# A change to a kernel

A Trainium2 kernel in raw Bass. Each change is traced through the code before it is run; then its result is given, and at the end why.

## The inputs

From the reference program:

~~~python
D_MODEL = 1024
BATCH = 1
SEQ = 256
DEPTH = 2
CHUNK = 64
Q_BLOCK = 128
HEAD_DIM = 64
EPS = 1e-6
NEG_INF = -1e30
A_HEADS = 8
A_KV_HEADS = 2
A_GROUP = A_HEADS // A_KV_HEADS
A_WINDOW = 128
A_WIN_CHUNKS = A_WINDOW // CHUNK
B_HEADS = 8
IDX_HEADS = 8
IDX_DIM = 32
TOPK_MAX = 256
C_HEADS = 8
C_Q_LORA = 384
C_KV_LORA = 256
C_NOPE = 64
C_ROPE = 32
C_V = 64
ROPE_BASE = 10000.0
NUM_BUCKETS = 32
MAX_DISTANCE = 128
N_BRANCH = 3
BRANCH_W = A_HEADS * HEAD_DIM
XA_HEADS = 4
XA_HEAD_DIM = D_MODEL // XA_HEADS
N_MEM = 256
D_FF = 3584
N_EXPERTS = 8
TOP_K_EXPERTS = 2
IN_SPLITS = (A_HEADS * HEAD_DIM, A_KV_HEADS * HEAD_DIM, A_KV_HEADS * HEAD_DIM,
             B_HEADS * HEAD_DIM, HEAD_DIM, HEAD_DIM,
             IDX_HEADS * IDX_DIM, IDX_DIM, IDX_HEADS,
             C_Q_LORA, C_KV_LORA, C_ROPE,
             N_BRANCH * D_MODEL)
IN_COLS = sum(IN_SPLITS)
kernel_name = "chunk_causal_hybrid_gated_mixers_moe"
~~~

The reference program's inputs, by name, type and shape:

~~~text
x: float32 [1, 256, 1024]
mem: float32 [1, 256, 1024]
rel_bias: float32 [32, 16]
norm_mix: float32 [2, 1024]
w_in: float32 [2, 1024, 5448]
sinks: float32 [2, 8]
mla_q_norm: float32 [2, 384]
mla_kv_norm: float32 [2, 256]
mla_w_uq: float32 [2, 384, 768]
mla_w_ukv: float32 [2, 256, 1024]
w_branch: float32 [2, 3, 512, 1024]
w_out: float32 [2, 1024, 1024]
norm_xa: float32 [2, 1024]
norm_mem: float32 [2, 1024]
xa_wq: float32 [2, 1024, 1024]
xa_wkv: float32 [2, 1024, 2048]
xa_wo: float32 [2, 1024, 1024]
norm_ffn: float32 [2, 1024]
ffn_w_gu: float32 [1, 1024, 7168]
ffn_w_down: float32 [1, 3584, 1024]
moe_w_router: float32 [1, 1024, 8]
moe_b_router: float32 [1, 8]
moe_w_gu: float32 [1, 8, 1024, 7168]
moe_w_down: float32 [1, 8, 3584, 1024]
final_norm: float32 [1024]
~~~

## The kernel

This version passes the check below. Parts that the changes do not touch are left out, as marked.

~~~python
from contextlib import ExitStack, contextmanager
import numpy as np
import concourse.bass as bass
from concourse import mybir
F32 = mybir.dt.float32
F32R = mybir.dt.float32r
I32 = mybir.dt.int32
ALU = mybir.AluOpType
ACT = mybir.ActivationFunctionType
AX = mybir.AxisListType
P = 128
S = 256
NT = S // P
D = 1024
KD = D // P
DEPTH = 2
# ... lines 17 to 20 left out
A_H, A_KV = 8, 2
# ... lines 22 to 26 left out
F = 3584
E = 8
BUCKETS = 32
# ... lines 30 to 35 left out
RAW = 2048
PIECE_SLOTS = 4
PIECE = 1024
UNITS = F // 512 * 6
PIECES = 2 * UNITS
C_IDENT, C_IOTA, C_TRI, C_ONES = 0, 128, 256, 384
C_COS, C_SIN, C_FLIP, N_CONST = 512, 544, 576, 704
def constants():
# ... lines 44 to 55 left out
    half, exact = BUCKETS // 2, BUCKETS // 4
# ... lines 57 to 61 left out
    onehot = (np.arange(BUCKETS)[:, None] == bucket[None, :]).astype(np.float32)
    return c, onehot
class Tally:
    def __init__(self, nc, ctx, known):
        self.nc, self.ctx, self.known = nc, ctx, known
        self.total, self.steps, self.per_trip = {}, {}, {}
# ... lines 68 to 72 left out
        self.total[s] = 0
        self.names[s] = name
        return s
    def mark(self, sem, *step, by=1):
        self.total[sem] += by
        self.last = (self.names[sem], self.total[sem], self.loop)
        if step:
            self.steps[step] = self.last
        return by
    def same(self, *step):
        self.steps[step] = self.last
# ... lines 84 to 86 left out
    def at(self, *step):
        if self.known is None:
            return 1
        name, value, loop = self.known[0][step]
        if loop is None or loop != self.loop:
            return value
        return self.i * self.known[1][(loop, name)] + value
    @contextmanager
    def perhaps(self):
        after = dict(self.total)
        yield
        self.total = after
# ... lines 99 to 111 left out
        before = dict(self.total)
# ... lines 113 to 117 left out
        for sem in self.total:
# ... lines 119 to 136 left out
        self.unit0, self.piece0 = unit0, piece0
        self.end = piece0 + len(self.pieces)
def plan(w):
    blocks, units, pieces, order = {}, [], [], []
# ... lines 141 to 177 left out
def mixer_stream(gu, down):
    out = []
    J = F // 512
# ... lines 181 to 192 left out
def trunk(nc, a, out, consts, onehot, known):
    with ExitStack() as ctx:
        tally = Tally(nc, ctx, known)
        mark, same, now, at, previous, final = tally.mark, tally.same, tally.now, tally.at, tally.previous, tally.final
        blocks, units, pieces, order, segments = plan(a)
# ... lines 198 to 207 left out
        hT_hi = place("hT_hi", [P, KD, S], F32R)
        hT_lo = place("hT_lo", [P, KD, S], F32R)
# ... lines 210 to 217 left out
        cst = place("cst", [P, N_CONST])
        lora_gain = place("lora_gain", [P, C_QL + C_KVL])
        stats = place("stats", [P, 96])
        sstats = place("sstats", [P, 5, NT, 4, 8])
        sinks = place("sinks", [P, DEPTH, 2, A_H])
# ... lines 223 to 252 left out
        merged = place("merged", [P, NT, D], offset=region + 56 * K1 + 512)
        gate = place("gate", [P, NT, D], offset=region + 64 * K1 + 512)
        gain = [place(f"gain{i}", [P, D], offset=region + 64 * K1 + 512 + 4 * K1 * i) for i in range(2)]
# ... lines 256 to 260 left out
        onehot_sb = place("onehot_sb", [BUCKETS, 384], offset=region)
        table_sb = place("table_sb", [BUCKETS, 16], offset=region + 2 * K1)
# ... lines 263 to 277 left out
        hid = place("hid", [P, 2, 512], offset=region + 15 * K1)
        sil = place("sil", [P, NT, 512], offset=region + 31 * K1)
        hidT_hi = place("hidT_hi", [P, 2, 4, P], F32R, offset=region + 19 * K1)
        hidT_lo = place("hidT_lo", [P, 2, 4, P], F32R, offset=region + 23 * K1)
# ... lines 282 to 292 left out
        sem = tally.semaphore
        raw_loaded = [sem(f"raw{i}_loaded") for i in range(RAW_SLOTS)]
        gain_loaded = [sem(f"gain{i}_loaded") for i in range(2)]
        bank_full = [sem(f"bank{b}_full") for b in range(8)]
        act_freed = [sem(f"bank{b}_freed_by_act") for b in range(8)]
        dve_freed = [sem(f"bank{b}_freed_by_dve") for b in range(8)]
# ... lines 299 to 302 left out
        consts_loaded = sem("consts_loaded")
        exp_ready = sem("exp_ready")
        expert_step = sem("expert_step")
        high_copied = sem("high_copied")
# ... lines 307 to 318 left out
        norm_ready = sem("norm_ready")
        out_stored = sem("out_stored")
        piece_used = sem("piece_used")
# ... lines 322 to 328 left out
        sinks_loaded = sem("sinks_loaded")
        squares_ready = sem("squares_ready")
        table_loaded = sem("table_loaded")
# ... lines 332 to 338 stand in the diff
        ident = cst[:, C_IDENT:C_IDENT + P]
        def heads(ap, n):
            return ap.rearrange("p (h k) -> p h k", h=n)
        def load_unit(sp, n, src, size, l_base=None, m=None):
            slot = n % RAW_SLOTS
            if n >= RAW_SLOTS:
                if m is None:
                    sp.wait_ge(low_ready, last_piece[n - RAW_SLOTS] + 1)
                else:
                    sp.wait_ge(low_ready, now(low_ready, l_base + 2 * (m - RAW_SLOTS) + 2))
            sp.dma_start(raw[:, slot, 0:size].rearrange("p (k n) -> p k n", k=src.shape[1]), src).then_inc(
                raw_loaded[slot], mark(raw_loaded[slot], "raw", n, by=16))
# ... lines 351 to 357 left out
        class Splitter:
            def __init__(self, eng, high):
                self.eng, self.high, self.next = eng, high, 0
            def one(self, p, unit, off, size):
                slot, ps = unit % RAW_SLOTS, p % PIECE_SLOTS
                src = raw[:, slot, off:off + size]
# ... lines 364 to 379 left out
            def dense(self, p, n):
                for q in range(p, p + n):
                    self.one(q, U0 + (q - P0) // 2, PIECE * ((q - P0) % 2), PIECE)
            def through(self, l, name, b, ahead=0):
                self.to(min(blocks[(l, name, b)].end + ahead, self.limit(l)))
            def upto(self, l, name, b, k):
                self.to(min(blocks[(l, name, b)].piece0 + k + 2, self.limit(l)))
# ... lines 387 to 457 left out
        J = F // 512
        def fill(pe, b, reader):
            if tally.total[b, "act"]:
                pe.wait_ge(act_freed[b], now(act_freed[b], tally.total[b, "act"]))
            if tally.total[b, "dve"]:
                pe.wait_ge(dve_freed[b], now(dve_freed[b], tally.total[b, "dve"]))
            tally.total[b, reader] += 1
        MIXERS = {
            "experts": (1, segments[1][0], segments[1][1], E, 0),
            "experts2": (1, segments[1][0] + UNITS * E, segments[1][1] + PIECES * E, E, 1),
        }
        U0, P0 = segments[0][:2]
        HALF_SQ = 84
# ... lines 471 to 477 stand in the diff
                    fill(pe, t, "dve")
# ... lines 479 to 495 stand in the diff
                pe.wait_ge(low_ready, at("low", p))
                for hi, lo, c, b, st, en in jobs:
# ... lines 498 to 535 stand in the diff
                    sp_.one(q, U0 + (q - P0) // 2, PIECE * ((q - P0) % 2), PIECE)
            def silu(g, free):
                act.wait_ge(piece_used, at(g, "G"))
                act.wait_ge(rstd_ready, at(0, "ffn", "rstd"))
                for t in range(NT):
                    if free:
                        act.wait_ge(dve_freed[2 + t], free[t])
                    act.activation(sil[:, t], bank[t][:, :], ACT.Silu, scale=rstd(0, "ffn", t)).then_inc(act_freed[t], mark(act_freed[t], g, "silu", t))
            def high_hidden(g):
                for t in range(NT):
                    act.wait_ge(bank_full[t], at(g, "hid", t))
# ... lines 547 to 551 left out
            with tally.trips(act, "dense", J - 1):
# ... lines 553 to 560 left out
        def dense_dve(dve, sp_):
# ... lines 562 to 568 left out
                    dve.scalar_tensor_tensor(hid[:, t], bank[2 + t][:, :], rstd(0, "ffn", t), sil[:, t], ALU.mult, ALU.mult).then_inc(
                        dve_freed[2 + t], mark(dve_freed[2 + t], g, "act", t))
            def low_hidden(g):
                for t in range(NT):
                    dve.wait_ge(high_copied, at("hi", g, "hid", t))
                    dve.tensor_tensor(hidT_lo[:, t], heads(bank[t][:, :], 4), hidT_hi[:, t].bitcast(F32),
                                      ALU.subtract).then_inc(dve_freed[t], mark(dve_freed[t], "lo", g, "hid", t))
            pieces(P0 + 2, 6)
            times_up("dense first")
            with tally.trips(dve, "dense", J - 1):
                pieces(P0 + 8, 8)
                low_hidden("dense")
                pieces(P0 + 16, 2)
                times_up("dense")
                pieces(P0 + 18, 2)
# ... lines 584 to 599 stand in the diff
                pe.wait_ge(norm_ready, at(1, "ffn", "normed", 1))
            for half in range(2):
                b = 7 - half
                fill(pe, b, "dve")
                for i in range(4):
                    for t in range(NT):
                        ins = pe.matmul(bank[b][:, i * P:(i + 1) * P], h[:, t, (4 * half + i) * P:(4 * half + i + 1) * P],
                                        pick[:, t], start=t == 0, stop=t == NT - 1)
                ins.then_inc(bank_full[b], mark(bank_full[b], g, "gather", which, half))
# ... lines 609 to 622 left out
        def mixer_pe(pe, g):
# ... lines 624 to 631 left out
            with tally.trips(pe, g, trips):
                q = [0]
                def piece(acts, k_of, outs, first, last):
                    p = p0 + q[0]
                    q[0] += 1
                    pe.wait_ge(high_ready, at("high", p))
                    hi, lo = acts
                    for c in range(PIECE // 512):
                        k = k_of(c)
                        wh = whi[:, p % PIECE_SLOTS, 512 * c:512 * c + 512]
                        o = bank[outs[c]][:, :]
                        pe.matmul(o, hi[:, k], wh, start=first and (c == 0 or outs[0] != outs[1]), stop=False)
                        pe.matmul(o, lo[:, k], wh, start=False, stop=False)
                    pe.wait_ge(low_ready, at("low", p))
                    for c in range(PIECE // 512):
                        wl = wlo[:, p % PIECE_SLOTS, 512 * c:512 * c + 512]
                        en = last and (c == 1 or outs[0] != outs[1])
                        ins = pe.matmul(bank[outs[c]][:, :], hi[:, k_of(c)], wl, start=False, stop=en)
                        if en and c == 0:
                            ins.then_inc(bank_full[4], mark(bank_full[4], g, "out0"))
                    ins.then_inc(piece_used, mark(piece_used, "used", p))
                def columns(name, j, b):
                    fill(pe, b, "act" if name == "G" else "dve")
                    for i in range(4):
                        piece((xg_hi, xg_lo), lambda c: 2 * i + c, (b, b), i == 0, i == 3)
                    same(g, name, j)
                def down(j):
                    pe.wait_ge(dve_freed[HID_BANK[j]], at("lo", g, "hid", j))
                    if j == 0:
                        fill(pe, 4, "act")
                        fill(pe, 5, "dve")
                    for i in range(4):
                        piece((hidT_hi[:, j % 2], hidT_lo[:, j % 2]), lambda c: i, (4, 5), j == 0 and i == 0, j == J - 1 and i == 3)
# ... lines 665 to 738 left out
        def mixer_dve(dve, sp_, g):
# ... lines 740 to 758 left out
            def add_back(which):
                for t in range(NT):
                    for nb in range(2):
                        b = BACK[t][nb]
                        dve.wait_ge(bank_full[b], at(g, "back", which, t, nb))
                        cs = slice(512 * nb, 512 * nb + 512)
# ... lines 765 to 811 left out
        def route(dve):
# ... lines 813 to 815 left out
                dve.scalar_tensor_tensor(rt[:, 0, t], bank[7][:, t * E:(t + 1) * E], rstd(1, "ffn", t), r_bias[:, :],
                                         ALU.mult, ALU.add).then_inc(*((dve_freed[7], mark(dve_freed[7], "logits")) if t else
                                                                       (vector_step, mark(vector_step))))
# ... lines 819 to 875 left out
            for rnd in range(2):
                dve.tensor_scalar(tab[:, rnd, 0:E, 0:2].rearrange("p e t -> p t e"), rt[:, 10], -float(P * rnd), None, ALU.add).then_inc(
# ... lines 878 to 881 left out
                dve.wait_ge(vector_step, tally.total[vector_step])
            dve.tensor_scalar(more[:, :], rs[:, 10:11], P + 0.5, None, ALU.is_gt).then_inc(more_known, mark(more_known, "more"))
# ... lines 884 to 894 stand in the diff
                while units[n] is not None:
                    src, k0, ku, col, width = units[n]
# ... lines 897 to 906 stand in the diff
                for m in range(2):
                    load_unit(sp, n + m, view[:, bass.ds(k + 2 * m, 2), :], RAW, base, None if base is None else m0 + m)
            def expert_trip(g, expert):
                l, u0, p0, trips, rnd = MIXERS[g]
                stream = mixer_stream(a["moe_w_gu"][0], a["moe_w_down"][0])
                for m, (_, _, _, src, row, ku, col, width) in enumerate(stream):
# ... lines 913 to 923 stand in the diff
                expert_trip("experts", i)
            def store_out(g):
                for t in range(NT):
                    sp.wait_ge(y_normed, at(g, "fin", "y", t))
                    sp.dma_start(out.rearrange("b (t p) d -> p (b t) d", p=P)[:, t:t + 1, :], y_out[:, t:t + 1, :]).then_inc(
                        out_stored, mark(out_stored, g, "out_stored", t, by=16))
            sp.wait_ge(more_known, at("more"))
            again = sp.value_load(more[0:1, 0:1], min_val=0, max_val=1)
            store_out("experts")
            with tally.perhaps(), sp.If(again > 0):
                sp.wait_ge(out_stored, at("experts", "out_stored", 1))
# ... lines 935 to 941 left out
        def _(pool):
            pool.dma_start(sinks[:, :, 0, :], a["sinks"].partition_broadcast(P)).then_inc(
                sinks_loaded, mark(sinks_loaded, "sinks", by=16))
            pool.memset(stats[:, 95:96], -0.5).then_inc(pool_step, mark(pool_step, "half"))
            pool.wait_ge(pool_step, at("half"))
            def load_gain(i, key, src):
                pool.dma_start(gain[i][:, :], src.partition_broadcast(P)).then_inc(
                    gain_loaded[i], mark(gain_loaded[i], *key, by=16))
            def power(key, cols):
                pool.wait_ge(mean_ready, at(*key, "ms"))
                c0, n = cols
                pool.tensor_tensor(stats[:, c0 + 2 * n:c0 + 3 * n], stats[:, c0 + n:c0 + 2 * n],
# ... lines 954 to 960 stand in the diff
            pool.memset(biasA[0:64, :, 0:64], NEG).then_inc(pool_step, mark(pool_step, "maskA0"))
# ... lines 962 to 1062 left out
        def _(act):
# ... lines 1064 to 1067 left out
            def half_square(l, q, t):
                cs = slice(512 * q, 512 * q + 512)
                act.activation(merged[:, t, cs], x[:, t, cs], ACT.Square, accum_out=half_sq(l, q, t)).then_inc(
                    squares_ready, mark(squares_ready, l, "ffn", "half", q, t))
            def norm_sums(l, name, src, junk):
                c0, n = cols(l, name)
                if tally.total[squares_ready]:
                    act.wait_ge(squares_ready, tally.total[squares_ready])
                for t in range(NT):
                    square((l, name, "ssq", t), src[:, t, :], junk[:, t, :], c0 + t)
# ... lines 1078 to 1081 left out
            def to_high(l, name, hi, halves=(0, 1)):
                for q in halves:
                    for t in range(NT):
                        transposed_high((l, name, t, q), hi, 4 * q, t, 4 + 2 * t + q)
# ... lines 1086 to 1112 left out
            def weighed_high(l, m, t):
                act.wait_ge(bank_full[PV_BANK[t]], at(l, m, "pv", t))
                if t == 0 and m != "A":
                    act.wait_ge(piece_used, at("lin", l, "YA" if m == "B" else "YB", 1, 1))
                act.activation(oT_hi[:, :, t * P:(t + 1) * P], heads(bank[PV_BANK[t]][:, :], 4), ACT.Copy).then_inc(
                    high_copied, mark(high_copied, l, m, "oT_hi", t))
# ... lines 1119 to 1121 left out
            def relu(l, t):
                for r in range(4):
# ... lines 1124 to 1146 stand in the diff
                evac(l, "PA", 1, 0, lambda b: pa1(b, 0))
                if l == 0:
# ... lines 1149 to 1275 left out
                sp_.upto(l, "XO", 1, 0)
                if tally.total[squares_ready]:
                    act.wait_ge(squares_ready, tally.total[squares_ready])
                for t in range(NT):
                    act.wait_ge(dve_freed[lin_bank(l, "XO", 0, t)], at("merge", l, "XO", 0, t))
                    half_square(l, 0, t)
# ... lines 1282 to 1289 stand in the diff
                to_high(l, "T3", hT_hi, (1,))
                if l:
# ... lines 1292 to 1315 left out
        def _(pe):
            def linear(l, name, b, hi, lo, *turned, first=0, last=None):
                blk = blocks[(l, name, b)]
                w_ = blk.width
                outs = [bank[lin_bank(l, name, b, t)][:, 0:w_] for t in range(NT)]
                if first == 0:
                    for t in range(NT):
                        fill(pe, lin_bank(l, name, b, t),
                             "act" if name[0] == "G" else "dve" if name in BOTH_DVE else ("act", "dve")[t])
                for n_, (u, off, k0, kp) in list(enumerate(blk.pieces))[first:last]:
                    p = blk.piece0 + n_
                    pe.wait_ge(high_ready, at("high", p))
                    for t in range(NT):
                        if turned and k0 % 4 == 0:
                            pe.wait_ge(high_copied, at("hi", l, *turned, t, k0 // 4))
                        for kk in range(kp):
                            pe.matmul(outs[t], hi[:, k0 + kk, t * P:(t + 1) * P], whi[:, p % PIECE_SLOTS, kk * w_:(kk + 1) * w_],
                                      start=k0 + kk == 0, stop=False)
                    for t in range(NT):
                        if turned and k0 % 4 == 0:
                            pe.wait_ge(dve_freed[4 + 2 * t + k0 // 4], at("lo", l, *turned, t, k0 // 4))
                        for kk in range(kp):
                            pe.matmul(outs[t], lo[:, k0 + kk, t * P:(t + 1) * P], whi[:, p % PIECE_SLOTS, kk * w_:(kk + 1) * w_],
                                      start=False, stop=False)
                    pe.wait_ge(low_ready, at("low", p))
                    for kk in range(kp):
                        k = k0 + kk
                        wl = wlo[:, p % PIECE_SLOTS, kk * w_:(kk + 1) * w_]
                        for t in range(NT):
                            ts = slice(t * P, (t + 1) * P)
                            ins = pe.matmul(outs[t], hi[:, k, ts], wl, start=False, stop=k == blk.kt - 1)
                            if k == blk.kt - 1 and t == 0:
                                ins.then_inc(
                                    bank_full[lin_bank(l, name, b, 0)], mark(bank_full[lin_bank(l, name, b, 0)], "lin", l, name, b, 0))
                    ins.then_inc(piece_used, mark(piece_used, "used", p))
                if last in (None, len(blk.pieces)):
                    same("lin", l, name, b, 1)
# ... lines 1353 to 1357 left out
            def turn_all(l, name, src, sem, step, halves=(0, 1)):
                for q in halves:
                    for t in range(NT):
                        pe.wait_ge(sem, at(*step(q, t)))
                        turn([(src[:, t, (4 * q + i) * P:(4 * q + i + 1) * P], P, i * P) for i in range(4)],
                             4 + 2 * t + q, "dve", l, name, t, q)
# ... lines 1364 to 1380 left out
            def weigh(l, m, t, v_of, groups):
# ... lines 1382 to 1392 left out
                ins.then_inc(bank_full[b], mark(bank_full[b], l, m, "pv", t))
# ... lines 1394 to 1400 left out
                    ins.then_inc(bank_full[4 + r], mark(bank_full[4 + r], l, "IB", t, r))
            pe.wait_ge(table_loaded, at("table"))
# ... lines 1403 to 1420 stand in the diff
                for i, (b, _, _) in enumerate(TA(l)):
                    if i < 2:
# ... lines 1423 to 1577 left out
                def weigh_x(t, q):
# ... lines 1579 to 1590 left out
                    ins.then_inc(bank_full[b], mark(bank_full[b], l, "X", "pv", t, q))
                linear(l, "XV", 1, mT_hi, mT_lo, last=2)
                turn_xprobs(0)
                linear(l, "XV", 1, mT_hi, mT_lo, first=2, last=3)
                turn_xprobs(1)
# ... lines 1596 to 1605 stand in the diff
                if l:
                    def router(hi, lo, k, st, en):
                        return pe.matmul(bank[0][0:E, 0:S], hi[:, k], lo[:, k], start=st, stop=en)
                    pe.wait_ge(router_low, at("r_lo"))
                    fill(pe, 0, "act")
                    for q in range(2):
                        if q:
                            turn_all(l, "T3", h, norm_ready, lambda q, t: (l, "ffn", "h", q, t), (1,))
                        for t in range(NT):
                            pe.wait_ge(high_copied, at("hi", l, "T3", t, q))
# ... lines 1616 to 1630 left out
                    tri, ones = cst[:, C_TRI:C_TRI + P], cst[:, C_ONES:C_ONES + P]
# ... lines 1632 to 1634 left out
                    pe.matmul(bank[6][:, 16:24], ones, rt[:, 5, 0], start=True, stop=False)
                    pe.matmul(bank[6][:, 16:24], ones, rt[:, 5, 1], start=False, stop=True).then_inc(
# ... lines 1637 to 1643 stand in the diff
                mixer_pe(pe, "experts2")
            pe.drain()
        @block.vector
        def _(dve):
# ... lines 1648 to 1672 left out
            def times_gain(l, name, q, t):
                cs = slice(512 * q, 512 * q + 512)
                if name == "XO":
                    dve.wait_ge(dve_freed[lin_bank(l, "XO", q, t)], at("merge", l, "XO", q, t))
                dve.tensor_tensor(h[:, t, cs], x[:, t, cs], gain[0][:, cs], ALU.mult).then_inc(
                    norm_ready, mark(norm_ready, l, "ffn" if name == "XO" else name, "h", q, t))
# ... lines 1679 to 1684 left out
            def to_low(l, name, hi, lo, halves=(0, 1)):
                for q in halves:
                    for t in range(NT):
                        transposed_low((l, name, t, q), hi, lo, 4 * q, t, 4 + 2 * t + q)
# ... lines 1689 to 1693 left out
                    ins = dve.tensor_scalar(dst, src, rstd(l, "mix", t), None, ALU.mult) if name in FROM_X else dve.tensor_copy(dst, src)
                    if i == len(ps) - 1:
                        ins.then_inc(dve_freed[bk], mark(dve_freed[bk], "evac", l, name, b, t))
            def scaled_scores(l, m, t, heads_of, buf, bias, scale):
                nk = NK[t]
                j0 = S - nk
                for b, hs in heads_of:
# ... lines 1701 to 1707 left out
                    src = heads(bank[b][:, 0:n * nk], n)
# ... lines 1709 to 1755 left out
            def merge(l, name, b, t, first):
# ... lines 1757 to 1759 left out
                cs = slice(512 * b, 512 * b + 512)
# ... lines 1761 to 1763 left out
                else:
                    dve.tensor_tensor(gate[:, t, cs], bank[bk][:, 0:512], gate[:, t, cs], ALU.mult).then_inc(
                        dve_freed[bk], mark(dve_freed[bk], "gated", l, name, b, t))
                    dve.wait_ge(dve_freed[bk], at("gated", l, name, b, t))
                    dve.tensor_tensor(merged[:, t, cs], merged[:, t, cs], gate[:, t, cs], ALU.add).then_inc(
                        merged_ready, mark(merged_ready, "merge", l, name, b, t))
            def add_to_x(l, name, b, t):
                bk = lin_bank(l, name, b, t)
                dve.wait_ge(summed(l, name, b, t), at("lin", l, name, b, t))
# ... lines 1773 to 1781 stand in the diff
                for n_, hh in enumerate([r + 4 * g for r in range(4) for g in range(2)]):
                    r, g = hh % 4, hh // 4
                    if g == 0:
                        dve.wait_ge(relu_ready, at(l, "relu", t, r))
                    src = bank[4 + r][:, g * nk:(g + 1) * nk]
# ... lines 1787 to 1799 left out
            def topk(l, t, name, b, k):
# ... lines 1801 to 1807 left out
                        sp_.toward(l, name, b, k)
                dve.tensor_scalar(sc, sc, 0.5 * TAKEN, NEG, ALU.is_gt, ALU.mult).then_inc(
# ... lines 1810 to 1822 stand in the diff
                evac(l, "PA", 0, 1, lambda b: [(tokAB[:, 1, 0:512], b[:, 0:512], 1.0)])
                evac(l, "PA", 1, 1, lambda b: pa1(b, 1))
# ... lines 1825 to 1828 left out
                                        heads(bank[4 + j][:, :], 2)).then_inc(dve_freed[4 + j], mark(dve_freed[4 + j], "biasB", j))
                sp_.upto(l, "PB", 0, 1)
# ... lines 1831 to 1836 stand in the diff
                sp_.upto(l, "PB", 1, 2)
                scaled_scores(l, "A", 1, pair_banks(1), smA[1], biasA, HD ** -0.5)
                sp_.upto(l, "PC", 0, 0)
                evac(l, "PB", 1, 1, lambda b: pb1(b, 1))
# ... lines 1841 to 1997 left out
                dve.wait_ge(gain_loaded[0], at(l, "ffn", "gain"))
                for t in range(NT):
                    add_to_x(l, "XO", 0, t)
                for t in range(NT):
                    times_gain(l, "XO", 0, t)
                sp_.through(l, "XO", 1)
# ... lines 2004 to 2011 stand in the diff
                c0, _ = cols(l, "ffn")
                for q in range(2):
                    for t in range(NT):
                        dve.wait_ge(squares_ready, at(l, "ffn", "half", q, t))
                c = HALF_SQ + 4 * l
                dve.tensor_tensor(stats[:, c0:c0 + 2], stats[:, c:c + 2], stats[:, c + 2:c + 4], ALU.add).then_inc(
                    vector_step, mark(vector_step))
                dve.wait_ge(vector_step, tally.total[vector_step])
                dve.tensor_scalar(stats[:, c0 + 2:c0 + 4], stats[:, c0:c0 + 2], 1.0 / D, EPS, ALU.mult, ALU.add).then_inc(
                    mean_ready, mark(mean_ready, l, "ffn", "ms"))
                to_low(l, "T3", hT_hi, hT_lo, (1,))
                if l:
                    dve.wait_ge(rstd_ready, at(l, "ffn", "rstd"))
                    for t in range(NT):
                        dve.tensor_scalar(h[:, t, :], h[:, t, :], rstd(l, "ffn", t), None, ALU.mult).then_inc(
                            norm_ready, mark(norm_ready, l, "ffn", "normed", t))
                if l:
                    route(dve)
# ... lines 2030 to 2039 stand in the diff
                    dve.wait_ge(squares_ready, at(g, "fin", "ssq", t))
                    dve.tensor_scalar(stats[:, c + 2 + t:c + 3 + t], stats[:, c + t:c + t + 1], 1.0 / D, EPS, ALU.mult,
                                      ALU.add).then_inc(mean_ready, mark(mean_ready, g, "fin", "ms", t))
                dve.wait_ge(gain_loaded[0], at("fin", "gain"))
                for t in range(NT):
                    dve.wait_ge(rstd_ready, at(g, "fin", "rstd", t))
                    dve.scalar_tensor_tensor(y_out[:, t, :], x[:, t, :], stats[:, c + 4 + t:c + 5 + t], gain[0][:, :],
                                             ALU.mult, ALU.mult).then_inc(y_normed, mark(y_normed, g, "fin", "y", t))
# ... lines 2048 to 2058 left out
def build(fresh, shapes):
    known = None
    for _ in range(2):
        nc = fresh()
        a = {n: nc.dram_tensor(f"in_{n}", shapes[n], F32, kind="ExternalInput").ap() for n in _INS}
        consts = nc.dram_tensor("in_consts", [P, N_CONST], F32, kind="ExternalInput").ap()
        onehot = nc.dram_tensor("in_onehot", [BUCKETS, 384], F32, kind="ExternalInput").ap()
        out = nc.dram_tensor("out", [1, S, D], F32, kind="ExternalOutput").ap()
        tally = trunk(nc, a, out, consts, onehot, known)
# ... lines 2068 to 2077 left out
~~~

## The check

Each version is built for the chip and then run in the instruction-level simulator with its race detector on. The run must end, and the outputs must be finite and agree with the reference within bounds. A version can fail by a data race, a semaphore race, a deadlock, NaN or inf, wrong values, a read of memory that it has not written, or a refusal by the build. The simulator fills memory that was never written with NaN and refuses most reads of bytes that still belong to an earlier tile.

## Change 1, to the kernel above

~~~diff
--- before.py
+++ after.py
@@ -332,7 +332,6 @@
         top_ready = sem("top_ready")
         vector_step = sem("vector_step")
         x_loaded = sem("x_loaded")
-        x_settled = sem("x_settled")
         y_normed = sem("y_normed")
         bias_dram = nc.dram_tensor("bias_by_difference", [16, 384], F32, kind="Internal")
         bank = [ctx.enter_context(nc.psum_tensor(f"bank{b}", [P, 512], F32)) for b in range(8)]
@@ -471,7 +470,7 @@
         def half_sq(l, q, t):
             c = HALF_SQ + 4 * l + 2 * q + t
             return stats[:, c:c + 1]
-        def dense_pe(pe, turn_rest):
+        def dense_pe(pe, turn_rest, turn_next):
             def turn_hidden(g, ready):
                 for t in range(NT):
                     pe.wait_ge(dve_freed[2 + t], ready[t])
@@ -479,17 +478,23 @@
                     for i in range(4):
                         ins = pe.transpose(bank[t][:, i * P:(i + 1) * P], hid[:, t, i * P:(i + 1) * P], ident)
                     ins.then_inc(bank_full[t], mark(bank_full[t], g, "hid", t))
-            def piece(p, jobs, half=None):
+            def piece(p, jobs, half=None, hidden=None):
                 pe.wait_ge(high_ready, at("high", p))
                 if half is not None:
                     for t in range(NT):
                         pe.wait_ge(high_copied, at("hi", 0, "T3", t, half))
+                if hidden is not None:
+                    for t in range(NT):
+                        pe.wait_ge(high_copied, at("hi", hidden, "hid", t))
                 for hi, lo, c, b, st, en in jobs:
                     wh = whi[:, p % PIECE_SLOTS, 512 * c:512 * c + 512]
                     pe.matmul(bank[b][:, :], hi, wh, start=st, stop=False)
                 if half is not None:
                     for t in range(NT):
                         pe.wait_ge(dve_freed[4 + 2 * t + half], at("lo", 0, "T3", t, half))
+                if hidden is not None:
+                    for t in range(NT):
+                        pe.wait_ge(dve_freed[t], at("lo", hidden, "hid", t))
                 for hi, lo, c, b, st, en in jobs:
                     wh = whi[:, p % PIECE_SLOTS, 512 * c:512 * c + 512]
                     pe.matmul(bank[b][:, :], lo, wh, start=False, stop=False)
@@ -498,38 +503,51 @@
                     wl = wlo[:, p % PIECE_SLOTS, 512 * c:512 * c + 512]
                     ins = pe.matmul(bank[b][:, :], hi, wl, start=False, stop=en)
                 ins.then_inc(piece_used, mark(piece_used, "used", p))
-            def columns(p, b0, i, first=None):
-                piece(p + i, [(hT_hi[:, 2 * i + c, t * P:(t + 1) * P], hT_lo[:, 2 * i + c, t * P:(t + 1) * P], c, b0 + t,
+            def columns(p, b0, i, half=None):
+                piece(p, [(hT_hi[:, 2 * i + c, t * P:(t + 1) * P], hT_lo[:, 2 * i + c, t * P:(t + 1) * P], c, b0 + t,
                                i == 0 and c == 0, i == 3 and c == 1) for c in range(2) for t in range(NT)],
-                      None if first is None else i // 2)
-            def gate_up(g, p, between=None):
+                      half)
+            def gate_up_first(g, p):
+                for b0, reader in ((0, "act"), (2, "dve")):
+                    for t in range(NT):
+                        fill(pe, b0 + t, reader)
+                for n_, (b0, i) in enumerate(((0, 0), (0, 1), (2, 0), (2, 1), (0, 2), (0, 3), (2, 2), (2, 3))):
+                    if n_ == 2:
+                        turn_rest()
+                    columns(p + n_, b0, i, None if b0 else i // 2)
+                    if i == 3:
+                        same(g, "GU"[b0 // 2])
+            def gate_up(g, p, between):
                 for b0, reader in ((0, "act"), (2, "dve")):
                     for t in range(NT):
                         fill(pe, b0 + t, reader)
                     for i in range(4):
-                        if g == "dense first" and b0 == 0 and i == 2:
-                            turn_rest()
-                        columns(p + 2 * b0, b0, i, 0 if g == "dense first" and b0 == 0 else None)
-                        if b0 and i == 1 and between:
+                        columns(p + 2 * b0 + i, b0, i)
+                        if b0 and i == 1:
                             turn_hidden(g, between)
                     same(g, "GU"[b0 // 2])
-            def down(g, p, last):
-                for t in range(NT):
-                    pe.wait_ge(dve_freed[t], at("lo", g, "hid", t))
+            def down(g, p):
                 for i in range(4):
-                    piece(p + i, [(hidT_hi[:, t, i], hidT_lo[:, t, i], c, 4 + 2 * t + c, False, last and i == 3)
-                                  for c in range(2) for t in range(NT)])
-            gate_up("dense first", P0)
+                    piece(p + i, [(hidT_hi[:, t, i], hidT_lo[:, t, i], c, 4 + 2 * t + c, False, False)
+                                  for c in range(2) for t in range(NT)], None, None if i else g)
+            def down_last(g, p):
+                for c in range(2):
+                    for n_ in range(2):
+                        if c and n_:
+                            turn_next()
+                        piece(p + 2 * c + n_, [(hidT_hi[:, t, 2 * n_ + k], hidT_lo[:, t, 2 * n_ + k], k, 4 + 2 * t + c, False, n_ == 1 and k == 1)
+                                               for k in range(2) for t in range(NT)], None, None if c or n_ else g)
+                    same("dense", "out", c)
+            gate_up_first("dense first", P0)
             pe.wait_ge(expert_step, at("dense", "zero"))
             for b in range(4, 8):
                 fill(pe, b, "dve")
                 pe.matmul(bank[b][:, :], hidT_hi[:, 0, 0], hT_hi[:, 0:2, :], start=True, stop=False)
             with tally.trips(pe, "dense", J - 1):
                 gate_up("dense", P0 + 8, [previous("dense", "act", t) for t in range(NT)])
-                down("dense", P0 + 16, False)
+                down("dense", P0 + 16)
             turn_hidden("dense last", [final("dense", "act", t) for t in range(NT)])
-            down("dense last", P0 + PIECES - 4, True)
-            same("dense", "out")
+            down_last("dense last", P0 + PIECES - 4)
         def dense_act(act, sp_):
             def pieces(p, n):
                 for q in range(p, p + n):
@@ -584,16 +602,15 @@
             pieces(P0 + PIECES - 4, 2)
             low_hidden("dense last")
             pieces(P0 + PIECES - 2, 2)
-            dve.wait_ge(piece_used, at("dense", "out"))
+        def dense_out(dve, c):
+            dve.wait_ge(piece_used, at("dense", "out", c))
+            cs = slice(512 * c, 512 * c + 512)
             for t in range(NT):
-                for c in range(2):
-                    b = 4 + 2 * t + c
-                    cs = slice(512 * c, 512 * c + 512)
-                    dve.tensor_tensor(x[:, t, cs], bank[b][:, :], x[:, t, cs], ALU.add).then_inc(
-                        dve_freed[b], mark(dve_freed[b], "dense", "added", t, c))
+                b = 4 + 2 * t + c
+                dve.tensor_tensor(x[:, t, cs], bank[b][:, :], x[:, t, cs], ALU.add).then_inc(
+                    dve_freed[b], mark(dve_freed[b], "dense", "added", t, c))
             for t in range(NT):
-                for c in range(2):
-                    dve.wait_ge(dve_freed[4 + 2 * t + c], at("dense", "added", t, c))
+                dve.wait_ge(dve_freed[4 + 2 * t + c], at("dense", "added", t, c))
         def gather_pe(pe, g, which):
             pe.wait_ge(expert_step, at(g, "pick", which))
             if which == "first":
@@ -884,11 +901,13 @@
         block = ctx.enter_context(nc.Block())
         @block.sync
         def _(sp):
-            sp.dma_start(onehot_sb[:, :], onehot).then_inc(table_loaded, mark(table_loaded, "onehot", by=16))
-            sp.dma_start(table_sb[:, :], a["rel_bias"]).then_inc(table_loaded, mark(table_loaded, "table", by=16))
-            sp.dma_start(x[:, :, :], a["x"].rearrange("b (t p) d -> p (b t) d", p=P)).then_inc(
-                x_loaded, mark(x_loaded, "x_in", by=16))
-            sp.dma_start(cst[:, :], consts).then_inc(consts_loaded, mark(consts_loaded, "consts", by=16))
+            x_in = a["x"].rearrange("b (t p) d -> p (b t) d", p=P)
+            sp.dma_start(ident, consts[:, C_IDENT:C_IDENT + P]).then_inc(consts_loaded, mark(consts_loaded, "ident", by=16))
+            sp.dma_start(x[:, :, 0:512], x_in[:, :, 0:512]).then_inc(x_loaded, mark(x_loaded, "x_in", 0, by=16))
+            sp.dma_start(gain[0][:, :], a["norm_mix"][0].partition_broadcast(P)).then_inc(
+                gain_loaded[0], mark(gain_loaded[0], 0, "mix", "gain", by=16))
+            sp.dma_start(x[:, :, 512:1024], x_in[:, :, 512:1024]).then_inc(x_loaded, mark(x_loaded, "x_in", 1, by=16))
+            sp.wait_ge(x_loaded, at("x_in", 0))
             n = 0
             def straight(l):
                 nonlocal n
@@ -897,10 +916,13 @@
                     view = src.rearrange("(k p) n -> p k n", p=P)[:, k0:k0 + ku, col:col + width]
                     load_unit(sp, n, view, ku * width)
                     n += 1
-            def dense_gu(j, n, base=None, m0=0):
+                    if n == 1:
+                        sp.dma_start(cst[:, C_IDENT + P:], consts[:, C_IDENT + P:]).then_inc(
+                            consts_loaded, mark(consts_loaded, "consts", by=16))
+            def dense_gu(j, n, base=None, m0=0, halves=(0, 1, 0, 1), sides=(0, 0, 1, 1)):
                 view = a["ffn_w_gu"].rearrange("e (k p) n -> p (e k) n", p=P)
                 for m in range(4):
-                    src = view[:, 4 * (m % 2):4 * (m % 2) + 4, bass.ds(512 * j + F * (m // 2), 512)]
+                    src = view[:, 4 * halves[m]:4 * halves[m] + 4, bass.ds(512 * j + F * sides[m], 512)]
                     load_unit(sp, n + m, src, RAW, base, None if base is None else m0 + m)
             def dense_down(k, n, base=None, m0=0):
                 view = a["ffn_w_down"].rearrange("e (k p) n -> p (e k) n", p=P)
@@ -913,11 +935,13 @@
                     view = src[bass.ds(expert, 1)].rearrange("e (k p) n -> p (e k) n", p=P)[:, row // P:row // P + ku, col:col + width]
                     load_unit(sp, u0 + m, view, ku * width, p0, m)
             straight(0)
-            dense_gu(0, U0)
+            dense_gu(0, U0, halves=(0, 0, 1, 1), sides=(0, 1, 0, 1))
             with tally.trips(sp, "dense", J - 1) as i:
                 dense_gu(i + 1, U0 + 4, P0 + 8, 0)
                 dense_down(4 * i, U0 + 8, P0 + 8, 4)
-            dense_down(4 * (J - 1), U0 + UNITS - 2)
+            for c in range(2):
+                load_unit(sp, U0 + UNITS - 2 + c, a["ffn_w_down"].rearrange("e (k p) n -> p (e k) n", p=P)
+                          [:, 4 * (J - 1):4 * J, 512 * c:512 * c + 512], RAW)
             n += UNITS
             straight(1)
             with tally.trips(sp, "experts", E) as i:
@@ -954,7 +978,6 @@
                                               stats[:, 95:96].to_broadcast([P, n]), ALU.pow).then_inc(
                                                   rstd_ready, mark(rstd_ready, *key, "rstd"))
                 pool.wait_ge(rstd_ready, at(*key, "rstd"))
-            load_gain(0, (0, "mix", "gain"), a["norm_mix"][0])
             power((0, "mix"), cols(0, "mix"))
             for j in range(4):
                 pool.wait_ge(act_freed[4 + j], at("biasA", j))
@@ -1124,23 +1147,30 @@
                     act.wait_ge(bank_full[4 + r], at(l, "IB", t, r))
                     v = bank[4 + r][:, 0:2 * NK[t]]
                     act.activation(v, v, ACT.Relu, scale=(I_D * I_H) ** -0.5).then_inc(relu_ready, mark(relu_ready, l, "relu", t, r))
+            act.dma_start(onehot_sb[:, :], onehot).then_inc(table_loaded, mark(table_loaded, "onehot", by=16))
+            act.dma_start(table_sb[:, :], a["rel_bias"]).then_inc(table_loaded, mark(table_loaded, "table", by=16))
             act.wait_ge(bank_full[4], at("bias_vec"))
             act.activation(bias_vec[:, :], bank[4][0:16, 0:384], ACT.Copy).then_inc(
                 act_freed[4], mark(act_freed[4], "bias_vec_out"))
             act.wait_ge(act_freed[4], at("bias_vec_out"))
             act.dma_start(bias_dram.ap(), bias_vec[:, :]).then_inc(bias_stored, mark(bias_stored, "bias_stored", by=16))
             for l in range(DEPTH):
-                if l == 0:
-                    act.wait_ge(x_loaded, at("x_in"))
-                else:
-                    act.wait_ge(x_settled, at("x_moved", l - 1, 1))
-                sp_.through(l, "PA", 0)
-                to_high(l, "T1", hT_hi)
-                norm_sums(l, "mix", x, merged)
+                sp_.upto(l, "PA", 0, -1)
+                to_high(l, "T1", hT_hi, (0,))
+                sp_.upto(l, "PA", 0, 0)
+                to_high(l, "T1", hT_hi, (1,))
                 if l == 0:
                     act.wait_ge(bias_stored, at("bias_stored"))
                     act.dma_start(bias_rows[:, :, :], bass.AP(tensor=bias_dram.ap().tensor, offset=0, ap=[[1, P], [384, 16], [1, S]])
                                    ).then_inc(bias_loaded, mark(bias_loaded, "bias_rows", by=16))
+                sp_.through(l, "PA", 0)
+                if l == 0:
+                    act.wait_ge(x_loaded, at("x_in", 1))
+                else:
+                    for t in range(NT):
+                        for c in range(2):
+                            act.wait_ge(dve_freed[4 + 2 * t + c], at("dense", "added", t, c))
+                norm_sums(l, "mix", x, merged)
                 sp_.upto(l, "PB", 0, 0)
                 act.wait_ge(rstd_ready, at(l, "mix", "rstd"))
                 evac(l, "PA", 0, 0, lambda b: [(tokAB[:, 0, 0:512], b[:, 0:512], 1.0)])
@@ -1282,8 +1312,9 @@
                 sp_.through(l, "XO", 1)
                 if not l:
                     sp_.dense(P0, 2)
+                act.wait_ge(piece_used, at("used", blocks[(l, "XO", 1)].piece0 + 1))
+                to_high(l, "T3", hT_hi, (0,))
                 act.wait_ge(piece_used, at("lin", l, "XO", 1, 1))
-                to_high(l, "T3", hT_hi, (0,))
                 for t in range(NT):
                     act.wait_ge(dve_freed[lin_bank(l, "XO", 1, t)], at("merge", l, "XO", 1, t))
                     half_square(l, 1, t)
@@ -1403,18 +1434,22 @@
             fill(pe, 4, "act")
             pe.matmul(bank[4][0:16, 0:384], table_sb[:, :], onehot_sb[:, :], start=True,
                       stop=True).then_inc(bank_full[4], mark(bank_full[4], "bias_vec"))
-            pe.wait_ge(consts_loaded, at("consts"))
+            pe.wait_ge(consts_loaded, at("ident"))
             for l in range(DEPTH):
-                turn_all(l, "T1", h, norm_ready, lambda q, t: (l, "mix", "h", q, t))
-                linear(l, "PA", 0, hT_hi, hT_lo, "T1")
+                if l == 0:
+                    turn_all(l, "T1", h, norm_ready, lambda q, t: (l, "mix", "h", q, t), (0,))
+                linear(l, "PA", 0, hT_hi, hT_lo, "T1", last=1)
+                turn_all(l, "T1", h, norm_ready, lambda q, t: (l, "mix", "h", q, t), (1,))
+                linear(l, "PA", 0, hT_hi, hT_lo, "T1", first=1)
                 linear(l, "PA", 1, hT_hi, hT_lo)
+                linear(l, "PB", 0, hT_hi, hT_lo, last=1)
                 if l == 0:
+                    pe.wait_ge(consts_loaded, at("consts"))
                     pe.wait_ge(bias_loaded, at("bias_rows"))
                     for j in range(8):
                         fill(pe, 4 + j % 4, ("act", "dve")[j // 4])
                         pe.matmul(bank[4 + j % 4][:, :], cst[:, C_FLIP:C_FLIP + P], bias_rows[:, 2 * j:2 * j + 2, :], start=True,
                                   stop=True).then_inc(bank_full[4 + j % 4], mark(bank_full[4 + j % 4], "bias", j))
-                linear(l, "PB", 0, hT_hi, hT_lo, last=1)
                 for t in range(NT):
                     pe.wait_ge(freed[t][lin_bank(l, "PA", 0, t)], at("evac", l, "PA", 0, t))
                     pe.wait_ge(freed[t][lin_bank(l, "PA", 1, t)], at("evac", l, "PA", 1, t))
@@ -1596,10 +1631,10 @@
                 weigh_x(0, 0)
                 linear(l, "XV", 1, mT_hi, mT_lo, first=3)
                 weigh_x(1, 0)
-                linear(l, "XO", 0, hT_hi, hT_lo, "X", "pv", last=2)
+                linear(l, "XO", 0, hT_hi, hT_lo, "X", "pv", last=1)
                 weigh_x(0, 1)
                 weigh_x(1, 1)
-                linear(l, "XO", 0, hT_hi, hT_lo, "X", "pv", first=2)
+                linear(l, "XO", 0, hT_hi, hT_lo, "X", "pv", first=1)
                 linear(l, "XO", 1, hT_hi, hT_lo, last=2)
                 turn_all(l, "T3", h, norm_ready, lambda q, t: (l, "ffn", "h", q, t), (0,))
                 linear(l, "XO", 1, hT_hi, hT_lo, first=2)
@@ -1637,7 +1672,8 @@
                         bank_full[6], mark(bank_full[6], "places"))
                     mixer_pe(pe, "experts")
                 else:
-                    dense_pe(pe, lambda: turn_all(0, "T3", h, norm_ready, lambda q, t: (0, "ffn", "h", q, t), (1,)))
+                    dense_pe(pe, lambda: turn_all(0, "T3", h, norm_ready, lambda q, t: (0, "ffn", "h", q, t), (1,)),
+                             lambda: turn_all(1, "T1", h, norm_ready, lambda q, t: (1, "mix", "h", q, t), (0,)))
             pe.wait_ge(more_known, at("more"))
             again = pe.value_load(more[0:1, 0:1], min_val=0, max_val=1)
             with tally.perhaps(), pe.If(again > 0):
@@ -1773,9 +1809,6 @@
                 cs = slice(512 * b, 512 * b + 512)
                 dve.tensor_tensor(x[:, t, cs], bank[bk][:, 0:512], x[:, t, cs], ALU.add).then_inc(
                     dve_freed[bk], mark(dve_freed[bk], "merge", l, name, b, t))
-            dve.wait_ge(sinks_loaded, at("sinks"))
-            dve.tensor_scalar(sinks[:, :, 1, :], sinks[:, :, 0, :], -1.0, None, ALU.mult).then_inc(vector_step, mark(vector_step))
-            dve.wait_ge(vector_step, tally.total[vector_step])
             def index_scores(l, t):
                 nk = NK[t]
                 sc = score[:, t, 0:nk]
@@ -1810,13 +1843,20 @@
                     mask_ready, mark(mask_ready, l, "topk", t))
             for l in range(DEPTH):
                 if l == 0:
-                    dve.wait_ge(x_loaded, at("x_in"))
-                dve.wait_ge(gain_loaded[0], at(l, "mix", "gain"))
-                for q in range(2):
+                    dve.wait_ge(gain_loaded[0], at(l, "mix", "gain"))
+                    for q in range(2):
+                        dve.wait_ge(x_loaded, at("x_in", q))
+                        for t in range(NT):
+                            times_gain(l, "mix", q, t)
+                sp_.upto(l, "PA", 0, -1)
+                to_low(l, "T1", hT_hi, hT_lo, (0,))
+                if l:
+                    dense_out(dve, 1)
                     for t in range(NT):
-                        times_gain(l, "mix", q, t)
+                        times_gain(l, "mix", 1, t)
+                sp_.upto(l, "PA", 0, 0)
+                to_low(l, "T1", hT_hi, hT_lo, (1,))
                 sp_.through(l, "PA", 0)
-                to_low(l, "T1", hT_hi, hT_lo)
                 norm_ms(l, "mix")
                 sp_.upto(l, "PB", 0, 0)
                 dve.wait_ge(rstd_ready, at(l, "mix", "rstd"))
@@ -1831,6 +1871,10 @@
                 take_out(l, "TA", TA(l))
                 sp_.upto(l, "PB", 1, 0)
                 evac(l, "PB", 0, 1, lambda b: [(tokAB[:, 1, 0:512], b[:, 0:512], 1.0)])
+                if l == 0:
+                    dve.wait_ge(sinks_loaded, at("sinks"))
+                    dve.tensor_scalar(sinks[:, :, 1, :], sinks[:, :, 0, :], -1.0, None, ALU.mult).then_inc(vector_step, mark(vector_step))
+                    dve.wait_ge(vector_step, tally.total[vector_step])
                 dve.wait_ge(pool_step, at("maskA"))
                 scaled_scores(l, "A", 0, pair_banks(0), smA[0], biasA, HD ** -0.5)
                 masked_max(l, "A", 0, 8, P, smA[0], True)
@@ -2004,8 +2048,8 @@
                 if not l:
                     sp_.dense(P0, 2)
                     dve.memset(hidT_hi[:, 0, 0].bitcast(F32), 0.0).then_inc(expert_step, mark(expert_step, "dense", "zero"))
+                to_low(l, "T3", hT_hi, hT_lo, (0,))
                 add_to_x(l, "XO", 1, 0)
-                to_low(l, "T3", hT_hi, hT_lo, (0,))
                 times_gain(l, "XO", 1, 0)
                 add_to_x(l, "XO", 1, 1)
                 times_gain(l, "XO", 1, 1)
@@ -2030,10 +2074,11 @@
                     mixer_dve(dve, sp_, "experts")
                 else:
                     dense_dve(dve, sp_)
+                    dense_out(dve, 0)
+                    dve.wait_ge(gain_loaded[0], at(1, "mix", "gain"))
+                    for t in range(NT):
+                        times_gain(1, "mix", 0, t)
                 sp_.next = segments[l][1] + PIECES * segments[l][2]
-                if l == 0:
-                    for t in range(NT):
-                        dve.tensor_copy(sstats[:, 4, t, 3, 4:5], x[:, t, 0:1]).then_inc(x_settled, mark(x_settled, "x_moved", l, t))
             def final_norm(g):
                 c = FIN_COLS[g]
                 for t in range(NT):
~~~

### Trace

1. Hunks in diff order.
 - `x_settled` is removed.
 - `dense_pe` gets `turn_next`; `piece` gets `hidden`. `gate_up_first` interleaves gate and up (banks 0-3). `down_last` splits the down output by column half (banks 4/6, then 5/7).
 - `dense_out(dve, c)` is split out of `dense_dve`.
 - SP prologue: `ident` and the rest of `cst` become two DMAs on `consts_loaded`. `x` becomes two DMAs on `x_loaded`. `gain[0]` moves here from Pool. `onehot`/`table` leave for ACT.
 - `dense_gu` takes `halves`/`sides`; the last down units become column halves.
 - ACT: T1 is done in halves, with new waits before `norm_sums`; T3 half 0 waits on a piece of XO 1.
 - PE: waits `ident` early and `consts` later; T1 in halves; PB 0 before the bias matmuls; XO 0 split at 1.
 - DVE: sinks negation moved; T1 in halves; `dense_out` calls; T3 `to_low` before `add_to_x`; `x_settled` increments gone.

2. First gate/up order. With `halves=(0,0,1,1), sides=(0,1,0,1)` the units are gate k0-3, up k0-3, gate k4-7, up k4-7, two pieces each. The PE list (0,0),(0,1),(2,0),(2,1),(0,2),(0,3),(2,2),(2,3) takes pieces 0..7 in that order, and `2*i + c` gives the matching k. `start` falls at i=0, c=0 and `stop` at i=3, c=1 in each bank. Half 1 of T3 is first needed at piece 4, where `half = i // 2` is 1; `turn_rest()` ran at n_=2. Consistent. "G" now ends at piece 5 instead of 3. DVE's `pieces(P0 + 2, 6)` covers it; ACT's matching lines are left out.

3. Last down. Unit c holds row tiles 4(J-1)..4J-1 of columns 512c..512c+511. Piece 2c+n_ holds hidden k = 2n_, 2n_+1, and bank 4+2t+c receives it. `stop` is at n_=1, k=1. `hidden` waits stand only on the first piece, and later pieces follow in PE program order. Values and indices agree.

4. Could `turn_next` deadlock? At c=1, n_=1 the PE waits on `norm_ready` for (1,"mix","h",0,t). DVE has by then split every dense piece, since the last two need only slots of pieces already used. It then runs `dense_out(dve, 0)`, which waits for `("dense","out",0)`, marked after piece 1 of the last four. It frees banks 4 and 6 and writes `h`. The transposes refill banks 4 and 6 through `fill`. Piece 3 needs nothing from those transposes. No cycle in the printed lines.

5. T1 of layer 1. Is `hT_hi` overwritten while dense matmuls read it? `transposed_high` is fed by the turn's `bank_full`. That turn is issued after all gate/up matmuls, and the Trainium skill's tensor-engine page has matmuls start and complete in program order. For half 1, DVE runs `dense_out(dve, 1)` and `times_gain` before PE can transpose. PA 0 piece 0 uses k 0-1 only; piece 2 (k0=4) waits on half 1, and piece 3 follows it in PE program order. ACT reads `x` for sums after waiting on all four "added" marks, which replaces `x_settled`.

6. T3 half 0 early. XO 1 reads `hT_hi`/`hT_lo`, and pieces 0 and 1 cover k 0-3 at width 512. ACT waits `used` of `piece0 + 1`, then overwrites only k 0-3. DVE's `to_low` follows ACT's copy of the same half. XO 1's remaining pieces read k 4-7. The overlap is disjoint.

7. ACT prologue. `onehot` (16) and `table` (32) share `table_loaded`, and PE waits `at("table")`, the full 32. Neither half can stand in for the other at a total. The Internal bias DMA is unchanged. This closes.

8. SP prologue, `x`. `x[:, :, 0:512]` adds 16 to `x_loaded` under key ("x_in",0), value 16. `x[:, :, 512:1024]` adds 16 more, value 32. Between them stands only the `gain[0]` DMA; SP issues both halves with no wait. Then `sp.wait_ge(x_loaded, at("x_in", 0))` asks for 16. DVE, at q=0, also asks for 16 before `times_gain` reads `x[:, t, 0:512]`.
 Can 16 be met without the first half having landed? Each DMA's 16 is posted as separate engines finish. The Trainium skill's DMA page says completion is not FIFO per issuing engine. It warns that when two DMAs in flight share a semaphore, an intermediate wait can pass on the later one's early completions. For example, 12 increments from half 0 plus 4 from half 1 give 16 with four engines' share of half 0 missing. Program order on SP does not help. Nothing printed orders the second DMA's increments after the wait at 16.

9. Same question for `cst`. `ident` makes `consts_loaded` 16 and the remainder makes it 32. The remainder is issued at `n == 1`, after the wait on `x_loaded` and the first raw load. The `x_loaded` wait for 16 can itself be met by a mixture of the two halves, so `ident` is not known complete when the remainder is issued. `pe.wait_ge(consts_loaded, at("ident"))` asks for 16 and can likewise be met by a mixture of the two. The time gap makes it less likely in practice but does not order it.

10. Do other semaphores avoid this? `raw_loaded[slot]` has one DMA in flight per slot, because `load_unit` waits `low_ready` before reuse. `x_loaded` and `consts_loaded` previously had one increment each. The waits at 32 (ACT's and DVE's x half 1, PE's and Pool's `consts`) are totals and sound; SP's wait at 16 on `x_loaded` and PE's on `consts_loaded` are not.

11. Remaining places. `gain[0]` is now written by SP and is the first mark on `gain_loaded[0]`; DVE waits it before reading, and later loads by Pool come after use. The sinks negation still stands before `scaled_scores(l, "A", 0, ...)`. PB 0 before the bias matmuls depends on `lin_bank`, whose lines are left out. XO 0 split at 1 leaves piece 1 later, and ACT's split order there is left out too.

12. Weighing. The dense and transpose rearrangements close on printed waits. Two possible deadlocks rest on unseen lines and carry little weight. The fault that follows from printed lines is the pair of 16-count waits on semaphores with two unordered DMAs in flight, met first at SP's wait on `x_loaded` in the prologue. A detector that checks which increments can meet a wait would report it whatever the timing. The forecast is a semaphore race; the remaining doubt is whether DMAs of one queue are treated as ordered.

Verdict before the run: it fails with a semaphore race (chance of passing: 32 in 100).

### Result

The version failed with a semaphore race.

~~~text
SemaphoreRace: SP (I-143) waits for semaphore $166 x_loaded >= 16, which can be met by SP (I-139) (incremented it to 16) and also by SP (I-141) (incremented it to 32): on hardware the wait may pass after either.
~~~

## Trying a fix

Step 8 found it: I-139 and I-141 are the two `x` DMAs, and I-143 is SP's wait for 16 on `x_loaded`. Step 9's `consts_loaded` has the same slip. Each DMA whose landing is awaited separately needs its own semaphore, which keeps the early issue.

~~~diff
--- before.py
+++ after.py
@@ -301,4 +301,5 @@
         bias_loaded = sem("bias_loaded")
         choice_ready = sem("choice_ready")
+        ident_loaded = sem("ident_loaded")
         consts_loaded = sem("consts_loaded")
         exp_ready = sem("exp_ready")
@@ -332,5 +333,5 @@
         top_ready = sem("top_ready")
         vector_step = sem("vector_step")
-        x_loaded = sem("x_loaded")
+        x_loaded = [sem(f"x_half{q}_loaded") for q in range(2)]
         y_normed = sem("y_normed")
         bias_dram = nc.dram_tensor("bias_by_difference", [16, 384], F32, kind="Internal")
@@ -903,10 +904,10 @@
         def _(sp):
             x_in = a["x"].rearrange("b (t p) d -> p (b t) d", p=P)
-            sp.dma_start(ident, consts[:, C_IDENT:C_IDENT + P]).then_inc(consts_loaded, mark(consts_loaded, "ident", by=16))
-            sp.dma_start(x[:, :, 0:512], x_in[:, :, 0:512]).then_inc(x_loaded, mark(x_loaded, "x_in", 0, by=16))
+            sp.dma_start(ident, consts[:, C_IDENT:C_IDENT + P]).then_inc(ident_loaded, mark(ident_loaded, "ident", by=16))
+            sp.dma_start(x[:, :, 0:512], x_in[:, :, 0:512]).then_inc(x_loaded[0], mark(x_loaded[0], "x_in", 0, by=16))
             sp.dma_start(gain[0][:, :], a["norm_mix"][0].partition_broadcast(P)).then_inc(
                 gain_loaded[0], mark(gain_loaded[0], 0, "mix", "gain", by=16))
-            sp.dma_start(x[:, :, 512:1024], x_in[:, :, 512:1024]).then_inc(x_loaded, mark(x_loaded, "x_in", 1, by=16))
-            sp.wait_ge(x_loaded, at("x_in", 0))
+            sp.dma_start(x[:, :, 512:1024], x_in[:, :, 512:1024]).then_inc(x_loaded[1], mark(x_loaded[1], "x_in", 1, by=16))
+            sp.wait_ge(x_loaded[0], at("x_in", 0))
             n = 0
             def straight(l):
@@ -1166,5 +1167,6 @@
                 sp_.through(l, "PA", 0)
                 if l == 0:
-                    act.wait_ge(x_loaded, at("x_in", 1))
+                    for q in range(2):
+                        act.wait_ge(x_loaded[q], at("x_in", q))
                 else:
                     for t in range(NT):
@@ -1435,5 +1437,5 @@
             pe.matmul(bank[4][0:16, 0:384], table_sb[:, :], onehot_sb[:, :], start=True,
                       stop=True).then_inc(bank_full[4], mark(bank_full[4], "bias_vec"))
-            pe.wait_ge(consts_loaded, at("ident"))
+            pe.wait_ge(ident_loaded, at("ident"))
             for l in range(DEPTH):
                 if l == 0:
@@ -1846,5 +1848,5 @@
                     dve.wait_ge(gain_loaded[0], at(l, "mix", "gain"))
                     for q in range(2):
-                        dve.wait_ge(x_loaded, at("x_in", q))
+                        dve.wait_ge(x_loaded[q], at("x_in", q))
                         for t in range(NT):
                             times_gain(l, "mix", q, t)
~~~

Each of the three semaphores now receives one DMA, so 16 can only mean that this DMA has landed. ACT reads both halves of `x` and now waits for both. The patch uses two more semaphores than the failing version, one more than the version before the change. A left-out reader of `cst` that relied on PE's former early wait for `consts`, or a deadlock around the split of `XO`, could still show; neither seems likely. Chance of passing: 77 in 100.

The patched version stopped with an error in the simulator.

~~~text
RuntimeError: Attempt to update semaphore #106 gain0_loaded in software dma but it must start at 0 and instead its value is 16
~~~

### A second try, on top of the first

The first fault is gone, and the error it hid now shows: semaphore #106, `gain0_loaded`, holds 16 when a software DMA first updates it, where it must start at 0. The change moved the load for `(0, "mix", "gain")` from Pool to SP but left it on `gain_loaded[0]`. SP's DMA is a hardware-generated one and raises the semaphore to 16. Pool's `load_gain` then makes its first use of that semaphore, and Pool's DMAs are software-generated. The Trainium skill's DMA page asks for a dedicated semaphore that is 0 at its first DMA use. A repair can keep the two kinds of DMA on separate semaphores. A new one for SP's load keeps the early load; only DVE's layer-0 wait among the printed lines has to follow it. No other semaphore mixes the two in the printed lines.

~~~diff
--- before.py
+++ after.py
@@ -294,4 +294,5 @@
         raw_loaded = [sem(f"raw{i}_loaded") for i in range(RAW_SLOTS)]
         gain_loaded = [sem(f"gain{i}_loaded") for i in range(2)]
+        first_gain_loaded = sem("first_gain_loaded")
         bank_full = [sem(f"bank{b}_full") for b in range(8)]
         act_freed = [sem(f"bank{b}_freed_by_act") for b in range(8)]
@@ -907,5 +908,5 @@
             sp.dma_start(x[:, :, 0:512], x_in[:, :, 0:512]).then_inc(x_loaded[0], mark(x_loaded[0], "x_in", 0, by=16))
             sp.dma_start(gain[0][:, :], a["norm_mix"][0].partition_broadcast(P)).then_inc(
-                gain_loaded[0], mark(gain_loaded[0], 0, "mix", "gain", by=16))
+                first_gain_loaded, mark(first_gain_loaded, 0, "mix", "gain", by=16))
             sp.dma_start(x[:, :, 512:1024], x_in[:, :, 512:1024]).then_inc(x_loaded[1], mark(x_loaded[1], "x_in", 1, by=16))
             sp.wait_ge(x_loaded[0], at("x_in", 0))
@@ -1846,5 +1847,5 @@
             for l in range(DEPTH):
                 if l == 0:
-                    dve.wait_ge(gain_loaded[0], at(l, "mix", "gain"))
+                    dve.wait_ge(first_gain_loaded, at(l, "mix", "gain"))
                     for q in range(2):
                         dve.wait_ge(x_loaded[q], at("x_in", q))
~~~

`gain_loaded[0]` is now raised by Pool alone, so it starts at 0, and the later totals in `mark` follow by themselves. SP's load has one semaphore, one DMA and one printed waiter. Pool's next write of `gain[0]` likely still waits for DVE's reads in left-out lines. One more semaphore is used. The run may not have got far past the prologue, so a deadlock or race in the reordered `T1`, `XO` or dense lines may still be hidden. Chance of passing: 76 in 100.

The patched version passed the check.

The passing run confirms the cure of both faults in the simulator; the patched version was not run on a chip. It adds no more order than the readers need and gives up no part of the change. The `ident_loaded` hunk was never tested alone. The first try's sentence that each DMA awaited separately needs its own semaphore is too strict: a shared one also serves where the later DMA's increments are ordered after the wait, or after the increments that the wait counts. That left-out lines order Pool's next write of `gain[0]` was a guess.

## Why change 1 failed

For `x`, the Trainium skill's DMA page decides: a DMA's 16 is made of increments from engines that finish independently, so a partial count with two DMAs in flight does not tell which bytes have landed. Before the change, `x` and `cst` each had one DMA on a semaphore of its own.

The second fault is another rule, borne out by the second run's error and put more widely on the same page: a semaphore that a software DMA updates must be 0 at its first use by one. Before the change the load of `norm_mix` for layer 0 was Pool's own, so `load_gain` found its count at 0.

The trace in hindsight. The forecast was right, and step 8 decided it. Step 10 holds in that `x_loaded` and `consts_loaded` had one increment each before. Step 9's second race was reported by no run of its own; the patched version removes it together with the first. Step 11 missed a fault: it passed SP's mark on `gain_loaded[0]` by order of use and did not ask whether Pool's `load_gain` may use a semaphore that SP's DMA has already raised. The second run shows that it may not. The patched version keeps the reordering of steps 4 and 11, so its pass settles, in the simulator, the deadlock doubts that step 12 left on unseen lines.

To carry over. When one load is split into several DMAs so that consumers can start early, check that no wait asks for a partial count that another of those DMAs can help to meet: give each part awaited alone its own semaphore, or order the later part's increments after that wait or after the increments that it counts. When a load moves to another engine, check too that no software-generated DMA finds the load's semaphore already raised at its own first use of it, where it must be 0.
